# A change to a kernel

A Trainium2 kernel in raw Bass. Each change is traced through the code before it is run; then its result is given, and at the end why.

## The inputs

From the reference program:

~~~python
D_MODEL = 1024
BATCH = 1
SEQ = 512
DEPTH = 2
MLA_HEADS = 8
MLA_Q_LORA = 256
MLA_KV_LORA = 128
MLA_NOPE = 64
MLA_ROPE = 32
MLA_V = 64
SWA_HEADS = 8
SWA_KV_HEADS = 2
SWA_HEAD_DIM = 64
SWA_WINDOW = 128
SB_HEADS = 8
SB_HEAD_DIM = 64
D_FF = 4 * D_MODEL
BLOCK = 128
ROPE_THETA = 10000.0
EPS = 1e-6
N_BRANCHES = 3
MIX_A = MLA_HEADS * MLA_V
MIX_B = SWA_HEADS * SWA_HEAD_DIM
MIX_C = SB_HEADS * SB_HEAD_DIM
SPLIT_SIZES = (
    MLA_Q_LORA, MLA_KV_LORA, MLA_ROPE,
    SWA_HEADS * SWA_HEAD_DIM, SWA_KV_HEADS * SWA_HEAD_DIM, SWA_KV_HEADS * SWA_HEAD_DIM,
    SB_HEADS * SB_HEAD_DIM, SB_HEADS * SB_HEAD_DIM, SB_HEADS * SB_HEAD_DIM,
    N_BRANCHES * D_MODEL,
)
IN_WIDTH = sum(SPLIT_SIZES)
SPLIT_POINTS = [int(v) for v in np.cumsum(SPLIT_SIZES)[:-1]]
kernel_name = "hybrid_mla_swa_sinks_stickbreak_gated"
_drawn_inputs = setup_inputs
def setup_inputs(seed: int = 0) -> dict:
    key = jax.random.key(seed)
    ks = jax.random.split(key, 24)
    f32 = jnp.float32
    def dense(k, fan_in, fan_out):
        return jax.random.normal(k, (DEPTH, fan_in, fan_out), f32) * fan_in ** -0.5
    def gain(k, n):
        return 1.0 + 0.05 * jax.random.normal(k, (DEPTH, n), f32)
    x = jax.random.normal(ks[0], (BATCH, SEQ, D_MODEL), f32)
    start = jax.random.randint(ks[1], (BATCH, 1), 0, 1024, dtype=jnp.int32)
    positions = start + jnp.arange(SEQ, dtype=jnp.int32)[None, :]
    return {
        "x": x,
        "positions": positions,
        "g_mix_pre": gain(ks[2], D_MODEL),
        "w_in": dense(ks[3], D_MODEL, IN_WIDTH),
        "b_gate": 0.02 * jax.random.normal(ks[4], (DEPTH, N_BRANCHES * D_MODEL), f32),
        "g_q_lat": gain(ks[5], MLA_Q_LORA),
        "g_kv_lat": gain(ks[6], MLA_KV_LORA),
        "w_uq": dense(ks[7], MLA_Q_LORA, MLA_HEADS * (MLA_NOPE + MLA_ROPE)),
        "w_ukv": dense(ks[8], MLA_KV_LORA, MLA_HEADS * (MLA_NOPE + MLA_V)),
        "swa_sinks": 0.5 * jax.random.normal(ks[9], (DEPTH, SWA_HEADS), f32),
        "w_o_mla": dense(ks[10], MIX_A, D_MODEL),
        "w_o_swa": dense(ks[11], MIX_B, D_MODEL),
        "w_o_sb": dense(ks[12], MIX_C, D_MODEL),
        "w_out": dense(ks[13], D_MODEL, D_MODEL),
        "g_mix_post": gain(ks[14], D_MODEL),
        "g_mlp_pre": gain(ks[15], D_MODEL),
        "w_up": dense(ks[16], D_MODEL, D_FF),
        "w_down": dense(ks[17], D_FF, D_MODEL),
        "g_mlp_post": gain(ks[18], D_MODEL),
    }
def setup_inputs(seed=0):
    import zlib
    import numpy as np
    out = dict(_drawn_inputs(seed))
    spreads = {}
    factors = {'b_gate': 7.508, 'g_q_lat': 5.988, 'g_kv_lat': 3.084, 'swa_sinks': 7.632}
    for name, (base, spread) in spreads.items():
        noise = np.random.default_rng([zlib.crc32(name.encode()), seed]).standard_normal(out[name].shape)
        drawn = base * np.exp(spread * noise) if base else spread * noise
        out[name] = __import__('jax').numpy.asarray(drawn.astype(out[name].dtype))
    for name, factor in factors.items():
        out[name] = (out[name] * factor).astype(out[name].dtype)
    return out
~~~

## The kernel

This version passes the check below. Parts that the changes do not touch are left out, as marked.

~~~python
from contextlib import ExitStack
import concourse.bass as bass
import numpy as np
from concourse import mybir
ALU = mybir.AluOpType
ACT = mybir.ActivationFunctionType
F32 = mybir.dt.float32
F32R = mybir.dt.float32r
I32 = mybir.dt.int32
P = 128
DEPTH, D, SEQ = 2, 1024, 512
HEADS, HEAD = 8, 64
ROPE_DIM, Q_LORA, KV_LORA = 32, 256, 128
D_FF = 4096
# ... lines 15 to 20 stand in the diff
CH = KT * P
GROUPS = D_FF // D
RING = 4
WARM = 28
def order():
    def mla(h, kinds):
        return [((kind, h), ("mla", h)) for kind in kinds]
    def own(*name):
        return [(name, name)]
    def turned(*name):
        return [(name, None)]
    def o(b, t):
        return [(("o", b, t), ("o", b, t // 2))]
    seq = [e for i in range(4) for e in own("latent", i)]
    seq += own("gate", 0, 0) + own("gate", 0, 1)
    for h in range(HEADS):
        seq += mla(h, ("mla_q", "mla_k") if h % 2 == 0 else ("mla_q",))
        if h == 0:
            seq += [(("mla_v", j), ("mla_v",)) for j in range(NB)]
        elif h + 1 < HEADS:
            seq += own("gate", 0, h + 1)
    seq += own("swa_k") + own("swa_vt") + own("swa_q", 0) + turned("swa_v") + own("swa_q", 1) + own("swa_q", 2)
# ... lines 43 to 70 left out
WIDTH = [4 * P if name == ("mla_v",) else (3 - name[1] % 2) * P if name[0] == "mla" else CH for name in C]
OUT_CHUNKS = [C["out", t] for t in range(KT)]
SIDE = [("latent", 2), ("up", 0, 2)]
APART = [("mla_v", j) for j in range(NB - 1)]
# ... lines 75 to 94 left out
CAUSAL_COLS, BANDED_COLS = 1280, 896
# ... lines 96 to 99 left out
        self.sem, self.per, self.now = sem, per, now
    def __call__(self, n):
        return self.sem, self.per * self.now[0] + n
def trunk(nc, A_x, A_pos, A_w, A_vec, A_const, A_trig, out):
    x_spill = nc.dram_tensor("x_spill", (P, KT, SEQ), F32).ap()
    now = [0]
    with ExitStack() as ctx:
        at = [nc.sbuf_base + (-nc.sbuf_base) % 32]
        def place(name, shape, dt, offset=None):
            size = int(np.prod(shape[1:])) * 4
            if offset is None:
                offset = at[0]
                at[0] += size + (-size) % 32
            return nc.alloc_sbuf_tensor_at(name, shape, dt, offset=offset)
# ... lines 114 to 125 left out
        rstd_x = place("rstd_x", [P, SEQ], F32)
# ... lines 127 to 154 left out
        mv_hi = place("mv_hi", [P, NB, PAIRS, 3, HEAD], F32R, r2 + 28672)
        mv_lo = place("mv_lo", [P, NB, PAIRS, 3, HEAD], F32R, r2 + 28672 + 12288)
# ... lines 157 to 162 left out
        wv_hi = place("wv_hi", [P, NB, 2, P], F32R, r2 + 20480)
        wv_lo = place("wv_lo", [P, NB, 2, P], F32R, r2 + 24576)
# ... lines 165 to 175 left out
        u_lo.append(place("u_lo1", [P, KT, SEQ], F32R, r2 + 16384))
        xsq = place("xsq", [P, KT, SEQ], F32, r2)
        csq = place("csq", [P, 3, SEQ], F32, r2 + 16384)
        ms2, rs02, rst2, rstd2 = (place(n, [P, 2, SEQ], F32, r1 + 4096 * i)
                                  for i, n in enumerate(("ms2", "rs02", "rst2", "rstd2")))
        cst_f = place("cst_f", [P, N_CONST], F32, r1)
        pos_i = place("pos_i", [P, SEQ], I32, r1 + 16384 + 14336)
        r3 = at[0]
        at[0] += 24576
        s_f = place("s_f", [P, CAUSAL_COLS], F32, r3)
        p_hi = place("p_hi", [P, CAUSAL_COLS], F32R, r3 + 5120)
        p_lo = place("p_lo", [P, CAUSAL_COLS], F32R, r3 + 10240)
        fb = [place("fb0", [P, CAUSAL_COLS], F32, r3), place("fb1", [P, CAUSAL_COLS], F32, r3 + 15360)]
        mx = place("mx", [P, SEQ], F32R, r3 + 15360)
        mxr = place("mxr", [P, SEQ], F32R, r3 + 17408)
        bs_f = [place(f"bs_f{s}", [P, BANDED_COLS], F32, r3 + 16896 * s) for s in range(2)]
        bp_hi = place("bp_hi", [P, BANDED_COLS], F32R, r3 + 3584)
        bp_lo = place("bp_lo", [P, BANDED_COLS], F32R, r3 + 7168)
        bmx = [place("bmx0", [P, SEQ], F32R, r1 + 16384 + 14336), place("bmx1", [P, SEQ], F32R, r3 + 10752)]
        bmxr = [place(f"bmxr{s}", [P, SEQ], F32R, r3 + 12800 + 2048 * s) for s in range(2)]
        of = place("of", [P, SEQ], F32, r3 + 20480)
# ... lines 197 to 203 stand in the diff
        rsq = place("rsq", [P, SEQ], F32, r3 + 14336)
        eps_x = place("eps_x", [P, SEQ], F32, r3 + 14336)
        hf = place("hf", [P, 3, SEQ], F32, r3 + 16384)
        gate = place("gate", [P, 2, SEQ], F32, r3 + 20480)
        relu = place("relu", [P, 2, SEQ], F32, r2 + 32768)
        usq = place("usq", [P, 2, SEQ], F32, r3 + 18432)
        cf = place("cf", [P, 3, SEQ], F32, r1 + 16384)
        ra = place("ra", [P, SEQ], F32, r1 + 16384 + 6144)
        rb = place("rb", [P, SEQ], F32, r1 + 16384 + 8192)
        rp_hi = place("rp_hi", [P, SEQ], F32R, r1 + 16384 + 10240)
        rp_lo = place("rp_lo", [P, SEQ], F32R, r1 + 16384 + 12288)
        tables = [place(f"tt{i}", [P, SEQ], F32, r1 + 16384 + (10240, 12288, 2048)[i]) for i in range(3)]
        cos_r, sin_r = cf[:, 1, :], cf[:, 2, :]
        COS, SIN, QPE, KCOS, KSIN = (tab[:, i, :] for i in range(5))
        mqf = place("mqf", [P, SEQ], F32, r1 + 16384 + 14336)
        bank = [ctx.enter_context(nc.psum_tensor(f"bank{i}", [P, SEQ], F32)) for i in range(8)]
        proj, score = bank[0:2], bank[2:5]
        pv_bank, rot_bank, norm_bank = bank[6], bank[7], bank[7]
        side_bank = bank[3]
        band = [[bank[2], bank[3]], [bank[4], bank[5]]]
        stick = [[(bank[2], 0), (bank[3], 0), (bank[4], 0)], [(bank[5], 0), (bank[7], 0), (bank[4], 256)]]
        STICK_COLS = (512, 512, 256)
        vec_loaded, angles_loaded, const_loaded = sem("vec_loaded"), sem("angles_loaded"), sem("const_loaded")
        x_loaded = [sem(f"x_loaded{t}") for t in range(KT)]
        angle_set = sem("angle_set")
        stored = sem("stored")
        spilled = sem("x_spilled")
        setup_act, setup_dve = sem("setup_act"), sem("setup_dve")
        loaded = [sem(f"loaded{s}") for s in range(RING)]
        free = [sem(f"tile_free{b}") for b in range(2)]
        def signal(name, per):
            return Signal(sem(name), per, now)
        whi = signal("w_hi_ready", CHUNKS)
        wlo = signal("w_lo_ready", CHUNKS)
        full = signal("tile_full", TILES)
        side_free = signal("side_free", 2)
        x_sq = signal("x_squared", 8)
        x_sum = signal("x_summed", 3)
        c_sq = signal("latent_squared", 3)
        c_sum = signal("latent_summed", 1)
# ... lines 244 to 250 stand in the diff
        hf_set = signal("latent_scaled", 3)
        lat_h = signal("latent_hi_ready", 3)
        lat_l = signal("latent_lo_ready", 3)
        hhi = signal("h_hi_ready", 16)
        hlo = signal("h_lo_ready", 16)
        scaled_y = signal("scaled_y", 16)
        res = signal("residual", 16)
        rsq_set = signal("rsq_set", 1)
        y_rsq = signal("y_rsq", 8)
        kr_part = signal("kr_part", 2)
        kr_sum = signal("kr_sum", 1)
        kr_hi = signal("kr_hi", 2)
        kr_lo = signal("kr_lo", 2)
        mq_f = signal("mla_q_f", 8)
        mq_h = signal("mla_q_hi", 8)
        mq_l = signal("mla_q_lo", 8)
        mk_h = signal("mla_k_hi", 8)
        mk_l = signal("mla_k_lo", 4)
        mv_h = signal("mla_v_hi", 4)
        mv_l = signal("mla_v_lo", 4)
        mv_ones = signal("mla_v_ones", 2)
# ... lines 272 to 328 left out
        def v_bank(j):
            return (bank[5], bank[7], pv_bank, tile_bank(("mla_v", NB - 1)))[j]
# ... lines 331 to 345 left out
        with nc.Block() as block:
# ... lines 347 to 377 left out
            def _(pe):
# ... lines 379 to 385 left out
                def add(o, stationary, moving):
# ... lines 387 to 391 left out
                def x_square_sum():
                    pe.wait_ge(*x_sum(3))
                    column_sums(norm_bank, [xsq[:, 0, :]]).then_inc(sum_all.sem, 1)
                def norm_sum(j):
                    pe.wait_ge(*summed(7 * j + 7))
                    pe.matmul(norm_bank[:, :], cst[:, ONE, :].bitcast(F32), acc[:, :], start=True, stop=False)
                    pe.wait_ge(*squared(KT * j + KT))
                    pe.matmul(norm_bank[:, :], cst[:, ONE, :].bitcast(F32), sq[:, 1, :], start=False, stop=True)\
# ... lines 400 to 433 left out
                def turn(name, of_name, src):
                    pe.wait_ge(*freed(of_name))
                    take_bank(name)
                    for j in range(NB):
# ... lines 438 to 447 left out
                def scores(pieces, banks, keys, queries, masks):
                    for n, (j, q0, w, b, col) in enumerate(pieces):
# ... lines 450 to 452 left out
                        for i, m in enumerate(masks[:w // P]):
                            mm = add(to[:, off + col + i * P:off + col + (i + 1) * P], cst[:, m, :],
# ... lines 455 to 457 left out
                def less_biggest(n, pieces, banks, biggest_):
                    pe.wait_ge(*mx_all(n + 1))
                    for i, (j, q0, w, b, col) in enumerate(pieces):
                        mm = add(banks[b][:, col:col + w], cst[:, NEG_PART, :], biggest_[:, q0:q0 + w])
# ... lines 462 to 494 left out
                def mla_v(j):
                    c, name = C["mla_v",], ("mla_v", j)
                    s, tok = chunk_at(c), slice(j * P, (j + 1) * P)
                    pe.wait_ge(*wlo(c + 1))
                    if j == NB - 1:
                        take_bank(name)
                    three(v_bank(j)[:, :], [((ckn_hi[:, tok], ckn_lo[:, tok]),
                                             (w_hi[:, s, 0:SEQ], w_lo[:, s, 0:SEQ]))]).then_inc(full.sem, 1)
# ... lines 503 to 513 left out
                def mla_values(h):
                    if h == 0:
                        pe.wait_ge(*mv_l(NB))
# ... lines 517 to 526 left out
                def band_scores(t):
                    pe.wait_ge(*rpo_l(t + 2))
                    pe.wait_ge(*p_exp(banks_of(HEADS + 2 * t)))
                    for n, (j, q0, w, b, col) in enumerate(BANDED):
# ... lines 531 to 536 left out
                        for r in range(2):
                            for i, m in enumerate([MASK_CAUSAL, MASK_PREV][:w // P]):
                                mm = add(band[r][b][:, col + i * P:col + (i + 1) * P], cst[:, m, :], cst[:, IDENT, :])
# ... lines 540 to 565 left out
                def stick_tail(h):
                    pe.wait_ge(*sp_l(h + 1))
                    for n, (j, q0, w, b, col) in enumerate(CAUSAL):
# ... lines 569 to 571 left out
                        for (j2, q2, w2, b2, col2) in CAUSAL:
# ... lines 573 to 577 left out
                            add(o, cst[:, m, :], sp_hi[:, s])
                            add(o, cst[:, m, :], sp_lo[:, s])
                        mm = add(to[:, off + col:off + col + P], cst[:, MASK_STRICT, :], cst[:, IDENT, :])
# ... lines 581 to 597 left out
                for now[0] in range(DEPTH):
# ... lines 599 to 607 left out
                    for j in range(NB):
                        mla_v(j)
# ... lines 610 to 706 left out
            def _(act):
                LN_EXP = "natural_log_exp_and_others"
                def split(c):
# ... lines 710 to 712 left out
                    act.wait_ge(loaded[gc % RING], 16 * (gc // RING + 1))
                    w = WIDTH[c % CHUNKS]
                    act.activation(w_hi[:, gc % RING, 0:w], raw[:, gc % RING, 0:w], ACT.Copy).then_inc(whi.sem, 1)
                def table_sin(n):
                    i = TABLES[n]
                    act.wait_ge(angle_set, n + 1)
                    act.activation(tab[:, i, :], tab[:, i, :], ACT.Sin).then_inc(setup_act, 1)
                def square(j, t, src):
                    if t == 0 and (j or now[0]):
                        act.wait_ge(*summed(7 * j))
                    elif t == 1 and (j or now[0]):
                        act.wait_ge(*sum_all(3 + j if j else 0))
                    elif t > 1:
                        act.wait_ge(*summed(7 * j + max(2, t - 1)))
                    act.activation(sq[:, t % 2, :], src, ACT.Square).then_inc(squared.sem, 1)
                def guess(n, to, src, bias, scale, square=None):
                    act.activation(to, src, ACT.Ln, bias=bias, scale=scale).then_inc(rs_guess.sem, 1)
                    act.wait_ge(*rs_guess(n + 1))
                    act.activation(to, to, ACT.Exp, scale=-0.5).then_inc(rs_guess.sem, 1)
                    if square is not None:
                        act.wait_ge(*rs_guess(n + 2))
# ... lines 734 to 740 stand in the diff
                    act.activation(h_hi[:, t, :], x[:, t, :], ACT.Copy, scale=gain).then_inc(hhi.sem, 1)
                def x_square(t):
                    act.activation(xsq[:, t, :], x[:, t, :], ACT.Square).then_inc(x_sq.sem, 1)
                def soft_out(n):
                    to, rows = dn[0:HEAD, :], slice(HEAD, P)
                    if n < HEADS:
                        if n % 2:
                            to, rows = dn[HEAD:P, :], slice(0, HEAD)
                        act.wait_ge(*pv_full(n + 1))
                        src = pv_bank[rows, :]
                    else:
                        act.wait_ge(*den(n - HEADS + 1))
                        src = dn[rows, :]
                    if n > 0:
                        act.wait_ge(*pv_free(n))
                    act.activation(to, src, ACT.Ln).then_inc(den_inv.sem, 1)
                    act.wait_ge(*den_inv(2 * n + 1))
                    act.activation(to, to, ACT.Exp, scale=-1.0).then_inc(den_inv.sem, 1)
                def band_hi(n):
                    soft_hi(HEADS + n, bs_f[n % 2][:, :], bp_hi[:, :])
                def sink_exp(n):
# ... lines 762 to 764 left out
                    act.activation(dn[HEAD:P, :], bmxr[n % 2][HEAD:P, :].bitcast(F32), ACT.Exp, scale=-1.0,
                                   bias=vec(V_SINK + head, slice(HEAD, P))).then_inc(sink_e.sem, 1)
                def out_hi(n):
                    b, q = n // 2 // PAIRS, n // 2 % PAIRS
                    act.wait_ge(*pv_free(n + 1))
                    act.activation(o_hi[b][:, q, :], of[:, :], ACT.Copy).then_inc(o_h.sem, 1)
                def soft_exp(n):
                    if n < HEADS:
                        to, banks, widths, scale = s_f, score, STICK_COLS, float((HEAD + ROPE_DIM) ** -0.5)
                    else:
                        to, banks, widths, scale = bs_f[n % 2], band[n % 2], (SEQ, BANDED_COLS - SEQ), 1.0
                    if n:
                        act.wait_ge(*p_l(n if n <= HEADS else n - 1))
                    for b, w in enumerate(widths):
                        act.wait_ge(*shift(banks_of(n) + b + 1))
                        act.activation(to[:, b * SEQ:b * SEQ + w], banks[b][:, 0:w], ACT.Exp, scale=scale)\
                           .then_inc(p_exp.sem, 1)
                def soft_hi(n, src, dst):
# ... lines 783 to 785 left out
                    act.activation(dst, src, ACT.Copy).then_inc(p_h.sem, 1)
                def mla_q(h):
                    act.wait_ge(*mq_f(h + 1))
                    act.activation(mq_hi[:, h % 2, :], mqf[:, :], ACT.Copy).then_inc(mq_h.sem, 1)
                    if h % 2 == 0:
                        tile_ready(("mla_k", h))
                        for s in range(2):
                            act.activation(mk_hi[0:HEAD, s, :], tile_bank(("mla_k", h))[HEAD * s:HEAD * (s + 1), :],
                                           ACT.Copy).then_inc(mk_h.sem, 1)
                    split(C["mla", h] + 2)
                def mla_v(j):
                    tile_ready(("mla_v", j))
                    act.activation(mv_hi[:, j, :, 0:3:2, :],
                                   v_bank(j)[:, :].rearrange("p (q r d) -> p q r d", q=PAIRS, r=2), ACT.Copy)\
                       .then_inc(mv_h.sem, 1)
                def rope(n, name, scale):
# ... lines 802 to 804 left out
                    act.activation(rp_hi[:, :], tile_bank(name)[:, :], ACT.Copy, scale=scale).then_inc(rp_h.sem, 1)
                def rope_out(n, dst):
                    act.wait_ge(*rp_sum(n + 1))
                    act.activation(dst, ra[:, :], ACT.Copy).then_inc(rpo_h.sem, 1)
                def stick_in(p, i):
# ... lines 810 to 818 left out
                    act.activation(stick_in_hi(p, i), src, ACT.Copy).then_inc(sbh.sem, 1)
# ... lines 820 to 827 left out
                def stick_hi(h):
# ... lines 829 to 831 left out
                    act.activation(sp_hi[:, :], fb[h % 2][:, :], ACT.Copy).then_inc(sp_h.sem, 1)
# ... lines 833 to 839 left out
                def stick_probs_hi(h):
                    act.wait_ge(*a_exp(3 * h + 3))
                    act.wait_ge(*pv_full(2 * HEADS + h))
                    act.activation(p_hi[:, :], fb[h % 2][:, :], ACT.Copy).then_inc(p_h.sem, 1)
                def stick_out(h):
                    rows = slice(HEAD * (h % 2), HEAD * (h % 2 + 1))
                    act.wait_ge(*pv_full(2 * HEADS + h + 1))
                    act.activation(o_hi[0][rows, h // 2, :], pv_bank[rows, :], ACT.Copy).then_inc(sbo_h.sem, 1)
                def gate_soft(t):
                    to = mix[:, t, :]
                    act.wait_ge(*freed(("gate", 0, t)))
                    act.activation(to, to, ACT.Exp, scale=-1.0, bias=less_b(t)).then_inc(gate_step.sem, 1)
# ... lines 852 to 854 left out
                    act.activation(to, to, ACT.Exp, scale=-1.0).then_inc(mix_gate.sem, 1)
# ... lines 856 to 858 left out
                def mix_high(t):
                    act.wait_ge(*mix_add(KT + t + 1))
                    act.activation(mix_hi[:, t, :], mix[:, t, :], ACT.Copy).then_inc(mix_h.sem, 1)
# ... lines 862 to 886 left out
                act.preload_act_table_set(LN_EXP)
                act.wait_ge(vec_loaded, 16)
                act.wait_ge(x_loaded[0], 16)
                next_in(0, vec(V_PRE, layer=0))
                x_square(0)
                for c in range(3):
                    split(c)
                for t in range(1, KT):
                    act.wait_ge(x_loaded[t], 16)
                    next_in(t, vec(V_PRE + t, layer=0))
                    x_square(t)
                split(3)
                for n in range(3):
                    table_sin(n)
                act.preload_act_table_set(LN_EXP)
                for now[0] in range(DEPTH):
                    tile_ready(("latent", 0))
                    act.activation(cf[:, 0, :], tile_bank(("latent", 0))[:, :], ACT.Copy)\
                       .then_inc(free_of(("latent", 0)), 1)
                    for i in range(3):
                        act.wait_ge(*freed(("latent", i)))
# ... lines 908 to 919 stand in the diff
                        act.wait_ge(*hf_set(i + 1))
                        act.activation(to, hf[:, i, :], ACT.Copy).then_inc(lat_h.sem, 1)
                    act.wait_ge(*kr_sum(1))
                    for s in range(2):
                        act.activation(mk_hi[HEAD:P, s, :], ra[HEAD:P, :], ACT.Copy).then_inc(kr_hi.sem, 1)
                    mla_q(0)
                    act.wait_ge(*kr_lo(1))
# ... lines 927 to 939 stand in the diff
                        if h + 2 < HEADS:
                            mla_q(h + 2)
                        if h == HEADS - 2:
                            rope(0, ("swa_k",), 1.0)
                        if h == HEADS - 1:
                            rope_out(0, wk_hi[:, :])
                            rope(1, ("swa_q", 0), 0.125)
                        soft_out(h)
                        if h + 3 < HEADS:
                            split(C["gate", 0, h + 3] + 2)
                        elif h == HEADS - 3:
                            split(C["swa_k",] + 2)
                        elif h == HEADS - 2:
                            split(C["swa_vt",] + 2)
                        else:
                            split(C["swa_q", 0] + 2)
                        if h + 1 < HEADS:
                            soft_exp(h + 1)
                            soft_hi(h + 1, s_f[:, :], p_hi[:, :])
                        if h % 2:
                            out_hi(h)
# ... lines 961 to 967 left out
                    act.activation(wv_hi[:, :, :, 0:HEAD],
                                   tile_bank(("swa_v",))[:, :].rearrange("p (j v d) -> p j v d", j=NB, v=2),
                                   ACT.Copy).then_inc(wv_h.sem, 1)
# ... lines 971 to 976 left out
                    for t in range(PAIRS):
# ... lines 978 to 982 left out
                        soft_exp(HEADS + n)
# ... lines 984 to 988 left out
                        soft_exp(HEADS + n + 1)
# ... lines 990 to 1057 left out
                    for t in range(KT):
# ... lines 1059 to 1061 left out
                        act.activation(y[:, t, :], tile_bank(name)[:, :], ACT.Copy).then_inc(free_of(name), 1)
# ... lines 1063 to 1088 left out
            def _(dve):
# ... lines 1090 to 1098 left out
                def angle_turns(i):
                    step(dve.tensor_scalar(ang, pos_f, trig_col(i, 0), None, ALU.mult))
                    step(dve.tensor_scalar(turns, ang, 1.0 / TWO_PI, 12582912.0, ALU.mult, ALU.add))
                    step(dve.tensor_scalar(turns, turns, -12582912.0, None, ALU.add))
                def angle_less(i, some):
                    for part in some:
                        step(dve.scalar_tensor_tensor(out=ang, in0=turns, scalar=-part, in1=ang,
                                                      op0=ALU.mult, op1=ALU.add))
# ... lines 1107 to 1109 left out
                def angle_ahead(i):
                    to = tab[:, i, :]
                    step(dve.tensor_scalar(turns, ang, trig_col(i, 1), PI_BELOW, ALU.add, ALU.is_gt))
                    step(dve.scalar_tensor_tensor(out=turns, in0=turns, scalar=-TWO_PI, in1=ang,
                                                  op0=ALU.mult, op1=ALU.add))
                    step(dve.tensor_scalar(turns, turns, trig_col(i, 1), PI_BELOW, ALU.add, ALU.min))
                    step(dve.tensor_scalar(to, turns, -PI_BELOW, None, ALU.max))
                    dve.sem_inc(angle_set, 1)
                def table_sign(i):
                    step(dve.tensor_scalar(tab[:, i, :], tab[:, i, :], trig_col(i, 3), None, ALU.mult))
                def split(c):
                    gc = now[0] * CHUNKS + c
                    if gc >= DEPTH * CHUNKS:
                        return
                    dve.wait_ge(*whi(c + 1))
                    w = WIDTH[c % CHUNKS]
                    dve.tensor_tensor(w_lo[:, gc % RING, 0:w], raw[:, gc % RING, 0:w],
                                      w_hi[:, gc % RING, 0:w].bitcast(F32), ALU.subtract).then_inc(wlo.sem, 1)
                def gather(j, t):
                    if t in (0, KT - 1):
                        return
                    dve.wait_ge(*squared(KT * j + t + 1))
# ... lines 1132 to 1159 stand in the diff
                                             in1=h_hi[:, t, :].bitcast(F32), op0=ALU.mult,
                                             op1=ALU.subtract).then_inc(hlo.sem, 1)
                def residual(n0, gain, then):
                    for t in range(KT + 2):
                        if t < KT:
                            n = n0 + t
                            if t > 2:
                                dve.wait_ge(*res(n - 2))
                            dve.scalar_tensor_tensor(out=hf[:, t % 3, :], in0=y[:, t, :], scalar=vec(gain + t),
                                                     in1=rstd[:, :], op0=ALU.mult, op1=ALU.mult).then_inc(scaled_y.sem, 1)
                        if 1 <= t <= KT:
                            n = n0 + t - 1
                            dve.wait_ge(*scaled_y(n + 1))
                            if n0 == 0:
                                dve.wait_ge(x_loaded[t - 1], 16 * (now[0] + 2))
                            dve.tensor_tensor(x[:, t - 1, :], x[:, t - 1, :], hf[:, (t - 1) % 3, :], ALU.add)\
                               .then_inc(res.sem, 1)
                        if t > 1 and then:
                            then(t - 2)
                def tile_ready(name):
                    dve.wait_ge(*full(T[name] + 1))
                def scaled(name, to, scale=1.0):
                    tile_ready(name)
                    if scale == 1.0:
                        ins = dve.tensor_tensor(to, tile_bank(name)[:, :], rstd_x[:, :], ALU.mult)
                    else:
                        ins = dve.scalar_tensor_tensor(out=to, in0=tile_bank(name)[:, :], scalar=scale, in1=rstd_x[:, :],
                                                       op0=ALU.mult, op1=ALU.mult)
# ... lines 1188 to 1212 left out
                def soft_out(n):
# ... lines 1214 to 1218 left out
                    dve.tensor_tensor(of[rows, :], pv_bank[own, :], dn[own, :], ALU.mult)\
# ... lines 1220 to 1226 left out
                def mla_q(h):
# ... lines 1228 to 1231 left out
                    dve.tensor_tensor(mqf[:, :], tile_bank(name)[:, :], QPE, ALU.mult).then_inc(mq_f.sem, 1)
# ... lines 1233 to 1247 left out
                def mla_v(j):
                    dve.wait_ge(*mv_h((j + 1) % NB + 1))
                    ins = dve.tensor_tensor(mv_lo[:, j, :, 0:3:2, :],
                                            v_bank(j)[:, :].rearrange("p (q r d) -> p q r d", q=PAIRS, r=2),
                                            mv_hi[:, j, :, 0:3:2, :].bitcast(F32), ALU.subtract)
                    ins.then_inc(mv_l.sem, 1)
                    if j == NB - 1:
                        dve.wait_ge(*mv_l(1))
                        dve.sem_inc(free_of(("mla_v", j)), 1)
                def mla_biggest(h):
                    biggest(h, CAUSAL, score, mx)
                def rope_in(n, name, scale):
# ... lines 1260 to 1262 left out
                    if scale == 1.0:
                        dve.tensor_tensor(rp_lo[:, :], tile_bank(name)[:, :], rp_hi[:, :].bitcast(F32), ALU.subtract)\
                           .then_inc(rp_l.sem, 1)
                    else:
                        dve.scalar_tensor_tensor(out=rp_lo[:, :], in0=tile_bank(name)[:, :], scalar=scale,
                                                 in1=rp_hi[:, :].bitcast(F32), op0=ALU.mult, op1=ALU.subtract)\
# ... lines 1269 to 1271 left out
                    dve.scalar_tensor_tensor(out=ra[:, :], in0=tile_bank(name)[:, :], scalar=scale, in1=cos_r,
                                             op0=ALU.mult, op1=ALU.mult).then_inc(free_of(name), 1)
                def rope_turn(n, name, dst, hi):
# ... lines 1275 to 1277 left out
                    dve.tensor_tensor(rb[:, :], rot_bank[:, :], sin_r, ALU.mult).then_inc(rot_used.sem, 1)
                    dve.wait_ge(*rot_used(n + 1))
                    dve.wait_ge(*freed(name))
                    dve.tensor_tensor(ra[:, :], ra[:, :], rb[:, :], ALU.add).then_inc(rp_sum.sem, 1)
# ... lines 1282 to 1286 left out
                def band_den(n):
                    dve.wait_ge(*pv_full(HEADS + n + 1))
                    dve.wait_ge(*sink_e(n + 1))
                    dve.tensor_tensor(dn[HEAD:P, :], pv_bank[HEAD:P, :], dn[HEAD:P, :], ALU.add).then_inc(den.sem, 1)
                def band_lo(n):
                    probs_lo(HEADS + n, bs_f[n % 2][:, :], bp_hi[:, :], bp_lo[:, :])
                def mixed(t):
# ... lines 1294 to 1296 left out
                    dve.tensor_tensor(mix[:, t, :], tile_bank(name)[:, :], mix[:, t, :], ALU.mult)\
# ... lines 1298 to 1340 left out
                def gated(b, t):
# ... lines 1342 to 1348 left out
                    dve.tensor_tensor(g, tile_bank(name)[:, :], g, ALU.mult).then_inc(free_of(name), 1)
# ... lines 1350 to 1353 left out
                def up(g):
                    for t in range(KT):
# ... lines 1356 to 1358 left out
                        if g == 1 and t == 4:
                            norm_refine(MPRE)
                            dve.tensor_tensor(rsq[:, :], rstd[:, :], rstd[:, :], ALU.mult).then_inc(rsq_set.sem, 1)
                        if g == GROUPS - 1:
# ... lines 1363 to 1365 left out
                            dve.scalar_tensor_tensor(out=relu[:, n % 2, :], in0=tile_bank(name)[:, :], scalar=0.0,
                                                     in1=rstd[:, :], op0=ALU.max, op1=ALU.mult).then_inc(free_of(name), 1)
# ... lines 1368 to 1370 left out
                        dve.tensor_tensor(usq[:, n % 2, :], relu[:, n % 2, :], relu[:, n % 2, :], ALU.mult)\
# ... lines 1372 to 1378 left out
                def down(g):
                    for t in range(KT):
# ... lines 1381 to 1385 left out
                        else:
# ... lines 1387 to 1390 left out
                            ins = dve.tensor_tensor(y[:, t, :], tile_bank(name)[:, :], y[:, t, :], ALU.add)
                        ins.then_inc(free_of(name), 1)
                        if g == GROUPS - 2:
                            dve.wait_ge(*freed(name))
                            dve.wait_ge(*rsq_set(1))
                            dve.tensor_tensor(y[:, t, :], y[:, t, :], rsq[:, :], ALU.mult).then_inc(y_rsq.sem, 1)
# ... lines 1397 to 1400 left out
                for l in range(DEPTH):
                    n = KT
                    dve.tensor_scalar(b_less[:, l * n:(l + 1) * n], vec_all[:, l * VECS + V_GATE:l * VECS + V_GATE + n],
                                      -1.0, None, ALU.mult).then_inc(bias_less, 1)
# ... lines 1405 to 1411 left out
                next_lo(0, 0, vec(V_PRE, layer=0))
                next_lo(1, 1, vec(V_PRE + 1, layer=0))
                angle_ahead(3)
                next_lo(2, 2, vec(V_PRE + 2, layer=0))
                next_lo(3, 3, vec(V_PRE + 3, layer=0))
                angle_ahead(2)
                next_lo(4, 4, vec(V_PRE + 4, layer=0))
                next_lo(5, 5, vec(V_PRE + 5, layer=0))
                dve.wait_ge(const_loaded, 16)
                step(dve.tensor_copy(tri01[:, :], cst_f[:, TRI01 * P:(TRI01 + 1) * P]))
                step(dve.tensor_copy(cst[:, :, :], cst_f[:, 0:9 * P].rearrange("p (a c) -> p a c", a=9)))
                next_lo(6, 6, vec(V_PRE + 6, layer=0))
                next_lo(7, 7, vec(V_PRE + 7, layer=0))
                split(3)
                dve.wait_ge(setup_act, 3)
                table_sign(4)
                table_sign(2)
                step(dve.memset(tab[0:HEAD, 2, :], 1.0))
                for now[0] in range(DEPTH):
                    dve.wait_ge(*x_sq(KT))
                    dve.tensor_tensor(xsq[:, 0:4, :], xsq[:, 0:4, :], xsq[:, 4:8, :], ALU.add).then_inc(x_sum.sem, 1)
# ... lines 1433 to 1456 stand in the diff
                    tile_ready(("latent", 3))
                    kr_bank = tile_bank(("latent", 3))
                    dve.tensor_tensor(ra[HEAD:P, :], kr_bank[0:HEAD, :], KCOS[HEAD:P, :], ALU.mult)\
                       .then_inc(kr_part.sem, 1)
                    dve.wait_ge(*sum_all(3))
                    dve.scalar_tensor_tensor(out=ms2[:, 1, :], in0=pv_bank[:, :], scalar=1.0 / KV_LORA, in1=eps_x[:, :],
                                             op0=ALU.mult, op1=ALU.add).then_inc(ms_set.sem, 1)
                    dve.tensor_tensor(rb[HEAD:P, :], kr_bank[HEAD:P, :], KSIN[HEAD:P, :], ALU.mult)\
# ... lines 1465 to 1481 stand in the diff
                    split(7)
                    mla_q(0)
                    dve.wait_ge(*kr_hi(1))
# ... lines 1485 to 1493 stand in the diff
                        mla_v(j)
                    split(C["gate", 0, 2] + 2)
                    probs_lo(0, s_f[:, :], p_hi[:, :], p_lo[:, :])
                    scaled(("gate", 0, 2), mix[:, 2, :])
                    for h in range(HEADS):
                        if h + 1 < HEADS:
                            mla_biggest(h + 1)
                        if h + 2 < HEADS:
                            mla_q(h + 2)
                            mla_qk(h + 2)
                        if h == HEADS - 2:
                            dve.wait_ge(*trig_r(2))
                            rope_in(0, ("swa_k",), 1.0)
                        if h == HEADS - 1:
                            rope_in(1, ("swa_q", 0), 0.125)
                        if h and h % 2 == 0:
                            out_lo(h - 1)
                        soft_out(h)
                        if h + 3 < HEADS:
                            split(C["gate", 0, h + 3] + 2)
                        elif h == HEADS - 3:
# ... lines 1515 to 1533 left out
                        if h == HEADS - 3:
# ... lines 1535 to 1537 left out
                            dve.tensor_tensor(cos_r, COS, rstd_x[:, :], ALU.mult).then_inc(trig_r.sem, 1)
                            dve.tensor_tensor(sin_r, SIN, rstd_x[:, :], ALU.mult).then_inc(trig_r.sem, 1)
# ... lines 1540 to 1543 left out
                    dve.tensor_tensor(wv_lo[:, :, :, 0:HEAD],
                                      tile_bank(("swa_v",))[:, :].rearrange("p (j v d) -> p j v d", j=NB, v=2),
# ... lines 1546 to 1680 left out
            def _(pool):
# ... lines 1682 to 1689 left out
                def mix_in(b, t):
# ... lines 1691 to 1695 left out
                    pool.tensor_tensor(mix[:, t, :], mix[:, t, :], gated_at(b, t), ALU.add).then_inc(mix_add.sem, 1)
                for now[0] in range(DEPTH):
                    pool.wait_ge(*kr_part(1))
                    pool.wait_ge(*freed(("latent", 3)))
                    pool.tensor_tensor(ra[HEAD:P, :], ra[HEAD:P, :], rb[HEAD:P, :], ALU.add).then_inc(kr_part.sem, 1)
                    pool.wait_ge(*kr_part(2))
                    pool.wait_ge(*rs_step(2))
                    pool.tensor_tensor(ra[HEAD:P, :], ra[HEAD:P, :], rstd_x[HEAD:P, :], ALU.mult).then_inc(kr_sum.sem, 1)
# ... lines 1704 to 1721 left out
                    for h in range(HEADS):
# ... lines 1723 to 1726 left out
                        for off in (0, 512, 896, 1024):
                            to = fb[h % 2][:, off:off + P]
                            pool.tensor_tensor(to, to, tri01[:, :], ALU.mult).then_inc(z_mask.sem, 1)
# ... lines 1730 to 1755 left out
def weight_stream(w_in, w_uq, w_ukv, w_o, w_out, w_up, w_down):
# ... lines 1757 to 1759 left out
    both = [np.concatenate([64 * t + r(64), 64 * (t + 4) + r(64)]) for t in range(PAIRS)]
    w_o = [w_o[0], w_o[1][np.concatenate(both)], w_o[2]]
    def make(kind, *a):
# ... lines 1763 to 1770 left out
        if kind == "mla_v":
# ... lines 1772 to 1781 left out
        if kind == "gate":
            return chunk(w_in, 2720 + D * a[0] + P * a[1] + r(P))
# ... lines 1784 to 1787 left out
        if kind == "up":
            return chunk(w_up, D * a[0] + P * a[1] + r(P))
        return chunk(w_down[D * a[0]:D * (a[0] + 1)], P * a[1] + r(P))
    return np.stack([make(*name) for name in C])
def kernel(**inputs):
# ... lines 1793 to 1819 left out
    return got.transpose(1, 0, 2).reshape(D, SEQ).T.reshape(1, SEQ, D)
~~~

## The check

Each version is built for the chip and then run in the instruction-level simulator with its race detector on. The run must end, and the outputs must be finite and agree with the reference within bounds. A version can fail by a data race, a semaphore race, a deadlock, NaN or inf, wrong values, a read of memory that it has not written, or a refusal by the build. The simulator fills memory that was never written with NaN and refuses most reads of bytes that still belong to an earlier tile.

## Change 1, to the kernel above

~~~diff
--- before.py
+++ after.py
@@ -15,6 +15,7 @@
 WINDOW = 128
 EPS = 1e-6
 THETA = 10000.0
+EPS_ROW = EPS * 1024 / 128
 KT = D // P
 NB = SEQ // P
 PAIRS = HEADS // 2
@@ -197,7 +198,6 @@
         dn = place("dn", [P, SEQ], F32, r3 + 22528)
         sq = place("sq", [P, 2, SEQ], F32, r3)
         acc = place("acc", [P, SEQ], F32, r3 + 4096)
-        ms = place("ms", [P, SEQ], F32, r3 + 6144)
         rs0 = place("rs0", [P, SEQ], F32, r3 + 8192)
         rst = place("rst", [P, SEQ], F32, r3 + 10240)
         rstd = place("rstd", [P, SEQ], F32, r3 + 12288)
@@ -244,7 +244,8 @@
         squared = signal("squared", 24)
         summed = signal("summed", 21)
         sum_all = signal("sum_all", 6)
-        ms_set = signal("mean_square_set", 7)
+        ms_set = signal("mean_square_set", 2)
+        eps_set = signal("eps_set", 1)
         rs_guess = signal("rs_guess", 12)
         rs_square = signal("rs_square", 6)
         rs_step = signal("rs_step", 12)
@@ -734,7 +735,7 @@
                         act.activation(square, to, ACT.Square).then_inc(rs_square.sem, 1)
                 def norm_guess(j):
                     act.wait_ge(*sum_all(4 + j))
-                    guess(6 + 2 * j, rs0[:, :], norm_bank[:, :], EPS, 1.0 / D)
+                    guess(6 + 2 * j, rs0[:, :], norm_bank[:, :], 0.0, 1.0 / D)
                 def tile_ready(name):
                     act.wait_ge(*full(T[name] + 1))
                 def next_in(t, gain):
@@ -908,12 +909,13 @@
                         act.activation(csq[:, i, :], cf[:, i, :], ACT.Square).then_inc(c_sq.sem, 1)
                     split(4)
                     act.wait_ge(*sum_all(1))
-                    guess(0, rs0[:, :], norm_bank[:, :], EPS, 1.0 / D, rst[:, :])
+                    guess(0, rs0[:, :], norm_bank[:, :], 0.0, 1.0 / D, rst[:, :])
+                    act.activation(eps_x[:, :], norm_bank[:, :], ACT.Copy, scale=EPS / D).then_inc(eps_set.sem, 1)
                     split(5)
                     split(6)
-                    act.wait_ge(*ms_set(3))
+                    act.wait_ge(*ms_set(1))
                     guess(2, rs02[:, 0, :], ms2[:, 0, :], 0.0, 1.0, rst2[:, 0, :])
-                    act.wait_ge(*ms_set(4))
+                    act.wait_ge(*ms_set(2))
                     guess(4, rs02[:, 1, :], ms2[:, 1, :], 0.0, 1.0, rst2[:, 1, :])
                     split(7)
                     for i, to in enumerate((cqn_hi[:, 0, :], cqn_hi[:, 1, :], ckn_hi[:, :])):
@@ -927,13 +929,13 @@
                     act.activation(mk_lo[HEAD:P, 1, :], mk_lo[HEAD:P, 0, :], ACT.Copy).then_inc(kr_lo.sem, 1)
                     if now[0]:
                         act.wait_ge(spilled, 16 * KT * now[0])
+                    mla_v(NB - 1)
                     split(C["mla_v",] + 2)
-                    mla_v(NB - 1)
                     mla_q(1)
                     for j in range(NB - 1):
                         mla_v(j)
+                    soft_exp(0)
                     split(C["gate", 0, 2] + 2)
-                    soft_exp(0)
                     soft_hi(0, s_f[:, :], p_hi[:, :])
                     act.wait_ge(bias_less, DEPTH)
                     for h in range(HEADS):
@@ -1132,28 +1134,23 @@
                     if t == 1:
                         if j:
                             dve.wait_ge(*sum_all(3 + j))
-                        dve.tensor_tensor(acc[:, :], sq[:, 0, :], sq[:, 1, :], ALU.add).then_inc(summed.sem, 2)
+                        dve.scalar_tensor_tensor(out=acc[:, :], in0=sq[:, 0, :], scalar=EPS_ROW, in1=sq[:, 1, :],
+                                                 op0=ALU.add, op1=ALU.add).then_inc(summed.sem, 2)
                     else:
                         dve.wait_ge(*summed(7 * j + t))
                         dve.tensor_tensor(acc[:, :], acc[:, :], sq[:, t % 2, :], ALU.add).then_inc(summed.sem, 1)
-                def newton(n, mean, start, t, to):
-                    dve.scalar_tensor_tensor(out=t, in0=t, scalar=-0.5, in1=mean,
+                def newton(n, total, count, start, t, to):
+                    dve.scalar_tensor_tensor(out=t, in0=t, scalar=-0.5 / count, in1=total,
                                              op0=ALU.mult, op1=ALU.mult).then_inc(rs_step.sem, 1)
                     dve.wait_ge(*rs_step(2 * n + 1))
                     dve.scalar_tensor_tensor(out=to, in0=t, scalar=1.5, in1=start,
                                              op0=ALU.add, op1=ALU.mult).then_inc(rs_step.sem, 1)
                     dve.wait_ge(*rs_step(2 * n + 2))
-                def mean_square(n, guess):
-                    dve.wait_ge(*rs_guess(guess))
-                    dve.tensor_scalar(ms[:, :], norm_bank[:, :], 1.0 / D, EPS, ALU.mult, ALU.add)\
-                       .then_inc(ms_set.sem, 1)
-                    dve.wait_ge(*ms_set(n))
                 def norm_refine(j):
-                    mean_square(5 + j, 7 + 2 * j)
                     dve.wait_ge(*rs_guess(8 + 2 * j))
                     dve.tensor_tensor(rst[:, :], rs0[:, :], rs0[:, :], ALU.mult).then_inc(rs_square.sem, 1)
                     dve.wait_ge(*rs_square(4 + j))
-                    newton(3 + j, ms[:, :], rs0[:, :], rst[:, :], rstd[:, :])
+                    newton(3 + j, norm_bank[:, :], D, rs0[:, :], rst[:, :], rstd[:, :])
                 def next_lo(t, n, gain):
                     dve.wait_ge(*hhi(n + 1))
                     dve.scalar_tensor_tensor(out=h_lo[:, t, :], in0=x[:, t, :], scalar=gain,
@@ -1433,24 +1430,23 @@
                     dve.wait_ge(*x_sum(1))
                     dve.tensor_tensor(xsq[:, 0:2, :], xsq[:, 0:2, :], xsq[:, 2:4, :], ALU.add).then_inc(x_sum.sem, 1)
                     dve.wait_ge(*x_sum(2))
-                    dve.tensor_tensor(xsq[:, 0, :], xsq[:, 0, :], xsq[:, 1, :], ALU.add).then_inc(x_sum.sem, 1)
+                    dve.scalar_tensor_tensor(out=xsq[:, 0, :], in0=xsq[:, 0, :], scalar=EPS_ROW, in1=xsq[:, 1, :],
+                                             op0=ALU.add, op1=ALU.add).then_inc(x_sum.sem, 1)
                     for i in (1, 2):
                         tile_ready(("latent", i))
                         dve.tensor_copy(cf[:, i, :], tile_bank(("latent", i))[:, :]).then_inc(free_of(("latent", i)), 1)
                     dve.wait_ge(*c_sq(2))
                     dve.tensor_tensor(csq[:, 0, :], csq[:, 0, :], csq[:, 1, :], ALU.add).then_inc(c_sum.sem, 1)
                     split(4)
-                    mean_square(1, 1)
-                    dve.tensor_scalar(eps_x[:, :], ms[:, :], EPS, None, ALU.mult).then_inc(ms_set.sem, 1)
                     dve.wait_ge(*rs_square(1))
-                    newton(0, ms[:, :], rs0[:, :], rst[:, :], rstd_x[:, :])
+                    newton(0, norm_bank[:, :], D, rs0[:, :], rst[:, :], rstd_x[:, :])
                     def latent_scaled(i):
                         dve.scalar_tensor_tensor(out=hf[:, i, :], in0=cf[:, i, :], scalar=vec(V_Q + i),
                                                  in1=rstd2[:, i // 2, :], op0=ALU.mult, op1=ALU.mult).then_inc(hf_set.sem, 1)
                     def latent_lo(i, lo, hi):
                         dve.wait_ge(*lat_h(i + 1))
                         dve.tensor_tensor(lo, hf[:, i, :], hi.bitcast(F32), ALU.subtract).then_inc(lat_l.sem, 1)
-                    dve.wait_ge(*ms_set(2))
+                    dve.wait_ge(*eps_set(1))
                     dve.wait_ge(*sum_all(2))
                     dve.scalar_tensor_tensor(out=ms2[:, 0, :], in0=bank[5][:, :], scalar=1.0 / Q_LORA, in1=eps_x[:, :],
                                              op0=ALU.mult, op1=ALU.add).then_inc(ms_set.sem, 1)
@@ -1465,17 +1461,17 @@
                        .then_inc(free_of(("latent", 3)), 1)
                     split(5)
                     split(6)
-                    dve.wait_ge(*ms_set(3))
+                    dve.wait_ge(*ms_set(1))
                     dve.wait_ge(*rs_square(2))
-                    newton(1, ms2[:, 0, :], rs02[:, 0, :], rst2[:, 0, :], rstd2[:, 0, :])
+                    newton(1, ms2[:, 0, :], 1, rs02[:, 0, :], rst2[:, 0, :], rstd2[:, 0, :])
                     latent_scaled(0)
                     latent_scaled(1)
                     scaled(("gate", 0, 0), mix[:, 0, :])
                     latent_lo(0, cqn_lo[:, 0, :], cqn_hi[:, 0, :])
                     latent_lo(1, cqn_lo[:, 1, :], cqn_hi[:, 1, :])
-                    dve.wait_ge(*ms_set(4))
+                    dve.wait_ge(*ms_set(2))
                     dve.wait_ge(*rs_square(3))
-                    newton(2, ms2[:, 1, :], rs02[:, 1, :], rst2[:, 1, :], rstd2[:, 1, :])
+                    newton(2, ms2[:, 1, :], 1, rs02[:, 1, :], rst2[:, 1, :], rstd2[:, 1, :])
                     latent_scaled(2)
                     scaled(("gate", 0, 1), mix[:, 1, :])
                     latent_lo(2, ckn_lo[:, :], ckn_hi[:, :])
@@ -1485,9 +1481,9 @@
                     dve.tensor_tensor(mk_lo[HEAD:P, 0, :], ra[HEAD:P, :], mk_hi[HEAD:P, 0, :].bitcast(F32),
                                       ALU.subtract).then_inc(kr_lo.sem, 1)
                     mla_qk(0)
+                    mla_v(NB - 1)
                     split(C["mla_v",] + 2)
                     mla_biggest(0)
-                    mla_v(NB - 1)
                     mla_q(1)
                     mla_qk(1)
                     for j in range(NB - 1):
~~~

### Trace

1. Hunks in order.
 - `EPS_ROW = EPS * 1024 / 128`: a new constant, 8e-6.
 - The place of `ms` (r3+6144) is removed.
 - `ms_set` goes from 7 to 2 per layer; `eps_set` is new, 1 per layer.
 - `norm_guess`: Ln bias EPS becomes 0.0.
 - ACT layer head: bias 0.0, a new ACT Copy `norm_bank` -> `eps_x` with `eps_set`, and `ms_set` waits 3, 4 become 1, 2.
 - ACT: `mla_v(NB - 1)` moves before `split(C["mla_v",] + 2)`; `soft_exp(0)` moves before the split of gate 2.
 - DVE `gather`: t == 1 adds EPS_ROW. `newton` takes a total and a count. `mean_square` is gone, and `norm_refine` reads `norm_bank`.
 - DVE layer head: EPS_ROW in the last xsq add, `newton(0, norm_bank...)`, and the `eps_set` wait.
 - Newtons 1 and 2 get count 1; their waits are renumbered.
 - DVE: `mla_v(NB - 1)` moves before the split and `mla_biggest(0)`.

2. Is epsilon counted once, at the right size? Each of 128 partitions gets 8e-6, so the column sum gains 1.024e-3 = EPS * 1024. Times 1/D that is EPS. In `gather` only t == 1 adds it; t = 2..6 add squares, and t = 7 comes through `sq[:, 1, :]` in `norm_sum`. For x, only the third `x_sum` add carries it. The Ln of `norm_bank / D` with bias 0.0 therefore equals the old value.

3. Newton: old t = -0.5 * t * ms. New t = (t * -0.5/1024) * total, with total = 1024 * (mean + EPS). Same value up to rounding. With count 1, `ms2` gives the old formula. The new `eps_x` is total * EPS/D = (mean + EPS) * EPS, equal to the old `ms * EPS`. Values hold.

4. Operand legality: `scalar_tensor_tensor` in newton has `t` in SBUF and one PSUM tensor, `norm_bank`, all fp32; a VectorE instruction may take one PSUM input. The ACT Copy reads PSUM and writes SBUF fp32. Both are allowed. `ms` has no remaining use in the printed lines.

5. Semaphore counts. `ms_set`: DVE increments once for `ms2[:, 0]` and once for `ms2[:, 1]`, total 2; both engines wait 1 then 2. `eps_set`: one increment, one wait at 1, per 1, so layer 1 waits for 2. `summed` keeps its increment of 2 at t == 1. These agree.

6. `eps_x` at r3+14336..16384, now written by ACT. Does an older reader, such as `rsq` in layer 0, still run? `rsq` is last read by DVE in `down(GROUPS - 2)`. ACT comes here after `sum_all(1)` of the next layer, which PE raises after `x_sum(3)`, from a later DVE instruction on a strict FIFO queue. That closes the write side. The DVE read of `eps_x` follows `eps_set(1)`.

7. `norm_bank` is bank[7], and its reads have been rearranged. For `norm_refine(j)`, ACT does Ln (`rs_guess` 7+2j) and then Exp on `rs0` (8+2j). DVE waits `rs_guess(8 + 2 * j)`, so the Ln read has finished before newton's read. Later PE overwrites: the next `norm_sum` waits on `summed`, which DVE raises after the refine for j = 0. For MPRE the refine stands in `up(1)`, t = 4, and whether other tiles use bank 7 meanwhile is in left-out lines; the old read stood at the same place.

8. The same question at the layer head. ACT's sequence: Ln of norm_bank -> rs_guess 1; Exp -> rs_guess 2; wait 2; Square into `rst` -> rs_square 1; then at once `act.activation(eps_x[:, :], norm_bank[:, :], ACT.Copy, scale=EPS / D)` -> eps_set 1. DVE's sequence: `split(4)`, `dve.wait_ge(*rs_square(1))`, then newton's first instruction reading `norm_bank`. What orders ACT's Copy with that read? `rs_square(1)` fires at the completion of Square, which stands before the Copy on the queue, so it says nothing of the Copy. The wait `eps_set(1)` on DVE comes only after `newton(0, ...)` and the two definitions. ACT waits on no `rs_step` before the Copy. Nothing orders the pair in either direction.

9. Is a read against a read harmless? The Trainium skill's PSUM page says ScalarE read with VectorE read on one bank and quadrant raises PSUM_COLLISION, reads against reads included, and readers mostly get wrong data. Both accesses here span all 128 partitions and 512 columns of bank 7. In time they start together: Square's completion releases DVE just as ACT reaches the Copy. DVE's only earlier work, `split(4)`, needs ACT's split 4, which precedes the guess, so DVE is likely already waiting. The removed code waited `rs_guess(1)` before its DVE read of the bank, after the only ACT read; no such guard covers the second ACT read.

10. Does a later PE write race the Copy? `mla_v(1)` writes bank[7] after `wlo` for the mla_v chunk, which DVE raises in `split(7)`, after `eps_set(1)`. Ordered.

11. Moved `mla_v(NB - 1)`: chunks are latent 0-3, gate 4, 5, mla 0 = 6, mla_v = 7, mla 1 = 8, gate 2 = 9. The PE tile needs `wlo(8)`, i.e. chunk 7, which both engines split by `split(7)`. ACT's postponed split is 9, which tile ("mla_v", 3) does not need, since the order puts mla_v before mla 1. DVE's `mla_v(3)` waits `mv_h(1)`, the first ACT mla_v, placed symmetrically. A cycle would arise only if PE ran `less_biggest(0)` before its mla_v loop, because DVE's `mla_biggest(0)` now stands later; PE lines 599 to 607 are left out, so this stays open.

12. Moved `soft_exp(0)`: it waits on `shift`, from PE after DVE's `mla_biggest(0)`. The postponed split is 11, used by a tile after mla_q(1) and gate 2, and DVE's split 11 follows its own `mla_biggest(0)`. No cycle in the printed lines.

13. Weighing. The arithmetic, counts and buffers hold. The fault found is the unordered pair on bank 7 in step 8, met in layer 0 right after the first guess, on any schedule, and before the moved mla_v calls. The open PE order in step 11 ranks below. The forecast is a PSUM bank conflict between ACT's `eps_x` Copy and DVE's newton read; the remaining chance is that the checker lets two reads pass.

Verdict before the run: it fails with a data race (chance of passing: 12 in 100).

### Result

The version failed with a data race.

~~~text
PsumBankConflict: PSUM bank conflict (core 0): DVE READ(bank7) and the earlier Activation READ(bank7) both use PSUM bank 7, partitions 0-31, and nothing orders them: the earlier instruction is Activation instruction #32 and engine DVE is only synchronized with Activation instructions through #31.
Prior Instruction I-10273 : ACT Activation out=[dt.float32@eps_x_133_set:[[512, 128], [1, 512]]] in=[dt.float32@bank7_set:[[512, 128], [1, 512]], 0, 0.0000000009765625, 0] func=ActivationFunctionType.Copy  update:S[eps_set]++1
Current Instruction I-12739 : DVE TensorScalarPtr wait:S[rs_square]>=1 out=[dt.float32@rst_130_set:[[512, 128], [1, 512]]] in=[dt.float32@rst_130_set:[[512, 128], [1, 512]], -0.00048828125, dt.float32@bank7_set:[[512, 128], [1, 512]]] op0=AluOpType.mult reverse0=False op1=AluOpType.mult reverse1=False apply_transpose=False is_tensor_scalar_addr=False is_scalar_tensor_tensor=True is_tensor_tensor_scan=False negate_second_output=False  update:S[rs_step]++1
~~~

## Trying a fix

Step 8 found this fault. Activation instruction #32, I-10273, is the `eps_x` Copy. DVE I-12739 is the first instruction of `newton(0, norm_bank[:, :], ...)`, whose `rs_square>=1` covers Activation only through #31, the Square. The `eps_set` wait stands too late to order their bank 7 reads.

~~~diff
--- before.py
+++ after.py
@@ -1440,4 +1440,5 @@
                     split(4)
                     dve.wait_ge(*rs_square(1))
+                    dve.wait_ge(*eps_set(1))
                     newton(0, norm_bank[:, :], D, rs0[:, :], rst[:, :], rstd_x[:, :])
                     def latent_scaled(i):
@@ -1447,5 +1448,4 @@
                         dve.wait_ge(*lat_h(i + 1))
                         dve.tensor_tensor(lo, hf[:, i, :], hi.bitcast(F32), ALU.subtract).then_inc(lat_l.sem, 1)
-                    dve.wait_ge(*eps_set(1))
                     dve.wait_ge(*sum_all(2))
                     dve.scalar_tensor_tensor(out=ms2[:, 0, :], in0=bank[5][:, :], scalar=1.0 / Q_LORA, in1=eps_x[:, :],
~~~

The `eps_set` wait now stands before `newton(0, ...)`, so the Copy has finished with bank 7 before DVE reads it. It also still covers the later reads of `eps_x`. The Copy waits for nothing that DVE does after this point, so no cycle arises, and all counts stay. The remaining risk is a second fault behind the first, chiefly the moved `mla_v(NB - 1)` against PE lines that are left out; the printed lines show no cycle there. Chance of passing: 83 in 100.

The patched version passed the check.

The run confirms that waiting for `eps_set(1)` before `newton(0, ...)` removes the conflict and brings no deadlock; the patched version was not run on a chip. The patch cures the fault: the bank read now follows the Copy. It keeps every part of the change. The printed lines show no second place to mend.

## Why change 1 failed

The rule comes from both the message and the Trainium skill's PSUM page: two engines on one bank and quadrant must be ordered, reads included. Before the change ACT read the bank once there, in the Ln, and DVE read it only after `rs_guess(1)`.

A chip could be harmed too, if the two reads overlap in time. That page reports PSUM_COLLISION for overlapping ScalarE and VectorE reads, mostly with wrong data.

The trace in hindsight. The forecast before the first run was right. Step 8 decided it, and step 9 gave the rule for two reads. One detail in step 9 is false: "DVE's only earlier work, `split(4)`" leaves out the x_sum adds, the two `cf` copies and the `csq` add printed before it. The claim that DVE is likely already waiting survives, since ACT's waits on those copies and its squares precede the guess. Step 11 left a possible cycle open because the PE lines are not printed; the patched version keeps the same moves of `mla_v(NB - 1)` and `soft_exp(0)`, so that doubt closes with no deadlock. Step 7's use of bank 7 by other tiles also rested on left-out lines, and the pass found no conflict there. Its remark that the old read stood at the same place holds for the call of `norm_refine` only: inside it, the old read needed `rs_guess(7 + 2 * j)`, while the new one comes after `rs_guess(8 + 2 * j)` and the square into `rst`, so the bank must keep its sum for longer.

To carry over. When a change adds a read of a PSUM bank on one engine, check that it is ordered, in one direction or the other, against every access of another engine to the same bank and quadrant, even if both only read. Where the other engine's access is meant to come later, it needs a wait that covers the new read, directly or through another engine's waits; one that counts the read itself or a later compute instruction of its engine does.
